# A change to a kernel

A Trainium2 kernel in raw Bass. Each change is traced through the code before it is run; then its result is given, and at the end why.

## The inputs

From the reference program:

~~~python
D_MODEL = 1024
BATCH = 1
SEQ = 256
DEPTH = 2
GRID_W = 64
CTX_LEN = 256
N_MIXERS = 2
GLA_HEADS = 4
GLA_DK = D_MODEL // 2
GLA_DV = D_MODEL
GLA_DK_HEAD = GLA_DK // GLA_HEADS
GLA_DV_HEAD = GLA_DV // GLA_HEADS
GLA_LOW_RANK = 16
GLA_GATE_NORM = 16.0
GLA_CHUNK = 64
ROPE_BASE = 10000.0
NA_HEADS = 16
NA_HEAD_DIM = D_MODEL // NA_HEADS
NA_KH = 8
NA_KW = 16
D_FF = 2816
CONV_W = 3
EPS = 1e-6
DEPTH_2 = 1
N_META = 16
D_MIX = D_MODEL
D_HYENA = D_MIX // 2
D_HGRN = D_MIX - D_HYENA
HYENA_ORDER = 2
SHORT_CONV = 3
FILTER_EMB = 33
FILTER_BANDS = (FILTER_EMB - 1) // 2
FILTER_HIDDEN = 64
DECAY_TARGET = 1e-2
FAST_DECAY_PCT = 0.3
SLOW_DECAY_PCT = 1.5
HGRN_HEAD_DIM = 128
HGRN_HEADS = D_HGRN // HGRN_HEAD_DIM
CHUNK = 64
N_GROUPS = 8
EXPERTS_PER_GROUP = 8
N_EXPERTS = N_GROUPS * EXPERTS_PER_GROUP
TOP_K = 2
D_EXPERT = D_MODEL // 2
MOE_BLOCK = 128
D_HYENA_PROJ = (HYENA_ORDER + 1) * D_HYENA
D_HGRN_PROJ = 5 * D_HGRN
D_IN_PROJ = D_HYENA_PROJ + D_HGRN_PROJ
def setup_inputs(seed=0):
    out = dict(first_inputs(seed))
    for name, value in second_inputs(seed + 1).items():
        if name != "x":
            out[name + "_2"] = value
    return out
def setup_inputs(seed=0):
    import zlib
    import numpy as np
    out = dict(_drawn_inputs(seed))
    spreads = {}
    factors = {'norm1_g': 3.395,
     'norm2_g': 3.411,
     'ffn_conv_b': 3.646,
     'gla_a_b': 3.18,
     'gla_norm_g': 5.121,
     'na_rpb': 7.567,
     'conv_b_2': 2.674,
     'filt_freq_2': 6.135,
     'hyena_norm_2': 5.34,
     'lb_fwd_2': 8.0,
     'lb_bwd_2': 8.0,
     'hgrn_norm_2': 6.954,
     'norm_mix_2': 3.166,
     'norm_ffn_2': 4.088,
     'norm_final_2': 5.642}
    for name, (base, spread) in spreads.items():
        noise = np.random.default_rng([zlib.crc32(name.encode()), seed]).standard_normal(out[name].shape)
        drawn = base * np.exp(spread * noise) if base else spread * noise
        out[name] = __import__('jax').numpy.asarray(drawn.astype(out[name].dtype))
    for name, factor in factors.items():
        out[name] = (out[name] * factor).astype(out[name].dtype)
    return out
~~~

## The kernel

This version passes the check below. Parts that the changes do not touch are left out, as marked.

~~~python
from contextlib import ExitStack
import numpy as np
import concourse.bass as bass
from concourse import mybir
F32 = mybir.dt.float32
F32R = mybir.dt.float32r
I32 = mybir.dt.int32
U32 = mybir.dt.uint32
ALU = mybir.AluOpType
ACT = mybir.ActivationFunctionType
AX_X = mybir.AxisListType.X
P = 128
D = 1024
DC = D // P
NT = 256
TT = 512
D_FF = 2816
FC = D_FF // P
HEADS = 4
# ... lines 20 to 22 left out
N_META = 16
T2 = N_META + NT
NFFT = 2 * T2
NF = T2 + 1
HY = 512
HC = HY // P
EMB, HID = 33, 64
NE, NG, EPG = 64, 8, 8
DE = 512
# ... lines 32 to 34 left out
WIN = 32
GE = P // 32
NGRP = NE // GE
EXTRA = (2 * NT - 1) // WIN
MIDDLE = NGRP // 2
KEY = 512
NSLOT = 8
# ... lines 42 to 47 stand in the diff
TTILE = [(0, 128), (128, 128), (256, T2 - 256)]
LATE_T = T2 - 32
# ... lines 50 to 61 left out
KA_N = 4 * 128
KG = {"perm": (0, 128), "cos": (128, 256), "sin": (384, 256), "scan": (640, 512)}
# ... lines 64 to 69 stand in the diff
ADA_AT = [ADA_EARLY + sum(ADA_BATCH[:b]) for b in range(len(ADA_BATCH) + 1)]
def first_block_slabs():
    out = []
    def add(kind, layer, index, kc, w, free, slot, after=None):
# ... lines 74 to 93 left out
    def cycled(kind, frees, order=None):
        wide(kind, [slot() for _ in frees], frees, order)
    ffn(0)
    cycled("na_w_qkv", [("na_q_mm", 4), ("na_q_mm", 8), ("na_k_mm", 4), ("na_k_mm", 8), ("na_v_mm", 8), ("na_v_mm", 16)])
    cycled("na_w_out", [("proj_mm", 12), ("proj_mm", 16)])
# ... lines 99 to 105 stand in the diff
    with ctx:
        def sb(name, shape, dt=F32):
# ... lines 108 to 116 left out
        S = Sems()
        pb = [ctx.enter_context(nc.psum_tensor(f"bank{i}", [P, 512], F32)) for i in range(8)]
# ... lines 119 to 122 left out
        sq = sb("sq", [P, 2, TT])
# ... lines 124 to 127 left out
        one1 = sb("one1", [P, P])
        eps = sb("eps", [P, 1])
# ... lines 130 to 136 left out
        def carve(start=0, tensor=None, limit=None):
            at = [start]
            flat = arena if tensor is None else tensor
            def take(*shape):
                n = int(np.prod(shape))
                v = flat[:, at[0]:at[0] + n]
                at[0] += n
                assert at[0] <= (limit or AW), (at[0], AW)
                if len(shape) == 2:
                    v = v.rearrange("p (a b) -> p a b", b=shape[1])
                if len(shape) == 3:
                    v = v.rearrange("p (a b c) -> p a b c", b=shape[1], c=shape[2])
                return v
            take.at = at
            return take
# ... lines 152 to 154 left out
        ident = ka[:, 0:128]
        in_chunk = [ka[:, 128:256], ka[:, 256:384]]
        striu = ka[:, 384:512]
# ... lines 158 to 193 left out
        def half(w, k):
# ... lines 195 to 220 left out
        zT = xflat[:, 0:DC * NT].rearrange("p (a b) -> p a b", b=NT)
# ... lines 222 to 225 left out
        y_cat, hy_u = t(DC, T2), t(12, T2)
# ... lines 227 to 234 left out
        t0 = carve(0)
# ... lines 236 to 248 left out
        u_tok, yf = t(3, HY), t(6, HY)
        t = carve()
        r_lg, r_t1, r_t2 = t(2, NG + NE), t(2, NE), t(2, NE)
        r_sm, r_oh, r_M = t(20, 2), t(6, 16), t(3, 2, NE)
        r_cnt, r_key, r_gate, r_kg, r_kx = t(7, NE), t(2, 2), t(2, 2), t(2, 2), t(2, 2)
        r_off, r_tab, r_cur, r_T = t(EXTRA), t(EXTRA + 1), t(1), t(4, P)
        assert t.at[0] <= DC * T2
        t = carve(DC * T2)
        z_tok, r_h2 = t(2, D), t(2, D)
        e_xw, y_at = t(2, DC, P), t.at[0]
        y_g = t(2, D)
# ... lines 260 to 269 stand in the diff
        place, place_r, landed, free, owner, count = [], [], [], [], {}, {}
        slot_of = [x[6] for x in slabs]
        for n, (_, _, _, kc, w, f, s, after) in enumerate(slabs):
# ... lines 273 to 294 left out
        e_slot = [arena[:, slot_at[0]:slot_at[0] + 4096], arena[:, slot_at[1]:slot_at[1] + 4096], ring[spec_ring[0]][:, :], hflat,
                  ring[spec_ring[1]][:, :], xflat, ring[out2_ring[0]][:, :], ring[out2_ring[1]][:, :]]
        ones_flat = ones[:, :, :].rearrange("p a b -> p (a b)")
        NINTH = NSLOT
# ... lines 299 to 306 stand in the diff
        block = ctx.enter_context(nc.Block())
# ... lines 308 to 326 left out
        seen = [0, 0]
# ... lines 328 to 341 left out
        def _(sp):
            sp.dma_start(xT[:, :, :], d["xT"].rearrange("p (c t) -> p c t", t=TT)).then_inc(S["xT_in"], 16)
            for n in range(len(slabs)):
                if free[n]:
                    sp.wait_ge(S[free[n][0]], free[n][1])
                if n == out2_slab:
                    sp.wait_ge(S["spec_mm"], 10)
                kc, w = slabs[n][3:5]
                sp.dma_start(place[n], d["slabs"][n, :, 0:kc * w].rearrange("p (c n) -> p c n", n=w)).then_inc(S[landed[n][0]], 16)
            weights = (d["w_gate_2"], d["w_up_2"], d["w_down_2"])
# ... lines 352 to 361 stand in the diff
                if n < NSLOT:
# ... lines 363 to 369 stand in the diff
            sp.wait_ge(S["tables"], 1)
            table = r_tab.bitcast(I32)
            n_extra = sp.value_load(table[0:1, EXTRA:EXTRA + 1], min_val=0, max_val=EXTRA)
            with sp.Fori(0, EXTRA) as j:
                with sp.If(j < n_extra):
                    e = sp.value_load(table[0:1, bass.ds(j, 1)], min_val=0, max_val=NE - 1)
                    sp.wait_ge(S["gu_mm"], GE * MIDDLE)
                    sp.wait_ge(S["down_mm"], GE * MIDDLE)
                    sp.wait_ge(S["x_done"], j + 1)
                    for part in range(3):
                        v = weights[part][bass.ds(e, 1), :, :].rearrange("o p n -> p (o n)")
                        sp.dma_start(e_slot[part], v).then_inc(S["x_in"], 16)
            sp.wait_ge(S["x_done"], n_extra + 1)
            for n in range(3 * GE * MIDDLE, 3 * NE):
                load(n)
            sp.wait_ge(S["out_set"], 1)
            sp.dma_start(out[0:P, :], r_h2[:, 0, :]).then_inc(S["stored"], 16)
            sp.wait_ge(S["stored"], 32)
        @block.gpsimd
        def _(pool):
            for i, n in ((0, 1024), (3, 512)):
                pool.memset(ones[:, i, :], 1.0 / n).then_inc(S["ones_set"], 1)
            pool.memset(one1[:, :], 1.0).then_inc(S["ones_set"], 1)
            pool.memset(ada_sc, 0.0).then_inc(S["zeroed"], 1)
            pool.memset(eps[:, :], EPS).then_inc(S["ones_set"], 1)
# ... lines 395 to 405 left out
                        pool.tensor_tensor(total, sq[:, q0 % 2, 0:T], sq[:, (q0 + 1) % 2, 0:T], ALU.add).then_inc(S["sq_used"], 2)
                    else:
                        pool.wait_ge(S["sq_used"], q0 + c)
                        pool.tensor_tensor(total, total, sq[:, (q0 + c) % 2, 0:T], ALU.add).then_inc(S["sq_used"], 1)
# ... lines 410 to 442 left out
            pool.wait_ge(S["sq_used"], norms["hyena"][0])
# ... lines 444 to 452 left out
            pool.wait_ge(S["o_mm"], A_O + HEADS)
# ... lines 454 to 459 stand in the diff
            def got(n):
                pe.wait_ge(S[landed[n][0]], landed[n][1])
                return place[n]
            def norm_chunk(name, c, chunks, bank, T, n):
# ... lines 464 to 467 left out
                mm(pb[bank][:, 0:T], ON[n], sq[:, (q0 + c) % 2, 0:T], start=c == 0, stop=c == chunks - 1).then_inc(S["sq_used"], 1)
# ... lines 469 to 471 left out
            def residual_norm(name, m, T):
                if m == DC - 1:
                    T = TT if name == "fin" else T
                    pe.wait_ge(S["sq_used"], norms[name][0] + DC - 1)
# ... lines 476 to 529 left out
            def ada_products(g, bank, o):
                w = got(ada_slab(g))
                for c in range(DC):
                    for j in range(4):
                        last = mm(bank[32 * j:32 * j + 32, o:o + P], ada_sc[:, c, :], w[:, c, P * j:P * j + P], start=c == 0, stop=c == DC - 1,
                                  skip_group_check=True)
# ... lines 536 to 687 left out
            for m in range(GLA_AHEAD):
                w = got(FIRST["gla_out"] + m // 4)
                for k in range(6):
                    mm(pb[m][:, :], w[:, k, 128 * (m % 4):128 * (m % 4) + 128], g_qk[:, 4 * (k % 2) + k // 2, :], start=k == 0, stop=False,
                       skip_group_check=True)
# ... lines 693 to 697 left out
            for m in range(DC):
# ... lines 699 to 701 left out
                for k in range(6 if m < GLA_AHEAD else 0, DC):
                    last = mm(pb[m % GLA_AHEAD][:, :], w[:, k, 128 * (m % 4):128 * (m % 4) + 128], g_qk[:, 4 * (k % 2) + k // 2, :], start=k == 0, stop=k == DC - 1,
                              skip_group_check=True)
# ... lines 705 to 747 left out
            def na_out(j):
# ... lines 749 to 758 left out
                for a in range(2):
                    last = mm(pb[j % 2][64 * a:64 * a + 64, 128:256], n_rs[:, (2 * j + a) % 6, 1:2].to_broadcast([P, 64]), ident, start=True, stop=True,
                              skip_group_check=True)
# ... lines 762 to 840 left out
            def head_scores(h):
# ... lines 842 to 846 left out
                for dr in range(2):
                    for tt in range(2):
                        o, t0 = P * (2 * dr + tt), P * tt
# ... lines 850 to 860 left out
                for dr in range(2):
                    for tt in range(2):
                        o, t0 = P * (2 * dr + tt), N_META + P * tt
# ... lines 864 to 874 left out
            def head_out(h):
# ... lines 876 to 881 left out
                for tt in range(2):
# ... lines 883 to 886 left out
                    for i, (c, dr, st) in enumerate(terms):
                        r0 = CH * (c % 2)
                        last = mm(bank[r0:r0 + CH, o:o + P], qe3[:, dr, CH * c:CH * c + CH], q_S[:, st, :], start=False, stop=i == len(terms) - 1,
                                  skip_group_check=True)
# ... lines 891 to 905 left out
            def spectrum(g):
# ... lines 907 to 912 left out
                for a, kt in enumerate(order):
                    r = 32 * (g % 4) if i < 4 else 0
                    rows = slice(r, r + 32) if kt == 2 else slice(0, P)
                    if i < 4:
                        last = mm(bank[:, :], dft_w(i, kt, r0=r), (f_hs if i < 2 else f_hd)[rows, od, kt, :], start=a == 0, stop=a == 2,
                                  skip_group_check=True)
# ... lines 919 to 966 left out
            for od in range(2):
                turn_b, dft_b, inv_b = HY_BANKS[od]
                for c in range(HC):
# ... lines 970 to 975 left out
                    for r in range(4):
                        last = mm(pb[turn_b[2]][32 * r:32 * r + 32, 128 * c:128 * c + 128], hy_u[:, c, LATE_T:T2], ident, start=True, stop=True,
                                  skip_group_check=True)
# ... lines 979 to 981 left out
                def late_tokens():
                    if not od:
                        pe.wait_ge(S["kd_cp"], A_KD + HEADS + 2)
                    for r, (i, ri) in enumerate(FOUR):
                        mm(pb[dft_b[i][ri]][:, :], dft_w(2 * ri + i, 2, r0=32 * r), u_tok[32 * r:32 * r + 32, 2, :], start=True, stop=False,
                           skip_group_check=True)
                def transform(i):
                    if i == 2:
                        pe.wait_ge(S["yf"], 3 * od + 1)
# ... lines 991 to 998 left out
                def back(i):
                    pe.wait_ge(S["yf"], 3 * od + i + 1)
                    m, tiles = (TAIL_M, (4,)) if i == 2 else (P, (i, 2 + i))
                    for c in range(HC):
                        if c == HC - 1 and i == 0 and not od:
                            pe.wait_ge(S["kd_cp"], A_KD + 2 * HEADS)
                        for n in tiles:
                            last = mm(pb[inv_b[c]][:, 0:T2], yf[0:m, n, 128 * c:128 * c + 128], w_inv[0:m, n, :], start=n == 0, stop=n == 4)
                        if i == 2:
                            last.then_inc(S["idft_mm"], 1)
# ... lines 1009 to 1014 left out
                back(1)
# ... lines 1016 to 1059 stand in the diff
                pe.wait_ge(S[name], before + 16 * use)
                return e_slot[s]
            def gather_mm(buf, hf, n):
                for c in range(4):
                    for i in range(2):
                        last = mm(pb[6 + hf][:, P * c:P * c + n], r_h2[:, i, 512 * hf + P * c:512 * hf + P * c + P], r_S[:, buf, i, 0:n],
                                  start=i == 0, stop=i == 1, skip_group_check=True)
                return last
            def sgt_turn(buf, n):
# ... lines 1069 to 1079 stand in the diff
                    last = pe.transpose(pb[2][:, 64 * a:64 * a + 64], e_hid[0:64, b, P * a:P * a + P], ident[0:64, 0:64])
                return last
# ... lines 1082 to 1085 left out
            def down(b, w):
                for a in range(2):
                    for half_ in range(2):
                        for q in range(4):
                            last = mm(pb[3 + b][32 * q:32 * q + 32, 0:256], e_hT[:, b, 64 * a + 32 * half_:64 * a + 32 * half_ + 32],
                                      w(2 * half_ + a, q), start=a + half_ == 0, stop=a + half_ == 2, skip_group_check=True)
                return last
            def combine_mm(buf, k, n):
# ... lines 1094 to 1106 stand in the diff
                    pe.wait_ge(S["z_add"], 4 * (g - 1))
                gather_mm(g % 2, hf, P).then_inc(S["xw_mm"], 1)
            def slots_turned(g):
                pe.wait_ge(S["S_set"], 2 * g + 2)
# ... lines 1111 to 1123 left out
            def expert(e):
                g, j, b = e // GE, e % GE, e % 2
                if j == 0 or e == 1:
                    pe.wait_ge(S["xw_cp0"], g + 1 + min(e, 1))
# ... lines 1128 to 1134 stand in the diff
                    gather(0, 1)
                    slots_turned(0)
# ... lines 1137 to 1188 left out
        def _(act):
# ... lines 1190 to 1195 left out
            def A(out, in_, func, **kw):
                if func in TABLE_OF:
                    tables(TABLE_OF[func])
                return act.activation(out, in_, func, **kw)
# ... lines 1200 to 1223 left out
                    A(o, b, func, **({} if scale is None else {"scale": scale(u)})).then_inc(S[evsem], 1)
# ... lines 1225 to 1302 left out
            def ffn(l, T):
                for i in range(FC):
# ... lines 1305 to 1314 left out
                    A(f_t1[:, i % 4, 0:T], pb[2 * i % 6][:, 0:T], ACT.Identity, bias=col("fcb", FC * l + i),
                      scale=col("fcw", (3 * l + 1) * FC + i)).then_inc(S["ffn_mid"], 1)
# ... lines 1317 to 1575 left out
            for h in range(HEADS):
                act.wait_ge(S["kd_tr"], A_KD + HEADS + 2 * (h // 2) + 2)
                o = 256 * (h % 2)
                A(y_cat[:, HC + h, N_META:T2], pb[6 + h // 2][:, o:o + 256], ACT.Copy, scale=col("hgn", h)).then_inc(S["kd_cp"], 1)
            for od in range(2):
                for i in range(3):
# ... lines 1582 to 1586 left out
                    A(u_tok[:, i, :], pb[HY_BANKS[od][0][i]][:, :], ACT.Copy).then_inc(S["u_cp"], 1)
# ... lines 1588 to 1611 stand in the diff
            def hidden_turned(b):
                return A(e_hT[:, b, :], pb[2][:, 0:P], ACT.Copy)
# ... lines 1614 to 1620 stand in the diff
                    act.wait_ge(S["comb_mm"], 4 * (g - 1))
                A(r_SgT[:, g % 2, :], pb[5][:, 0:256], ACT.Copy).then_inc(S["sgt_cp"], 1)
            def expert(e):
# ... lines 1624 to 1641 left out
                    act.wait_ge(S["comb_mm"], 4 * (g - 1))
# ... lines 1643 to 1650 stand in the diff
            n_extra = act.value_load(r_tab.bitcast(I32)[0:1, EXTRA:EXTRA + 1], min_val=0, max_val=EXTRA)
# ... lines 1652 to 1657 left out
            for e in range(GE * MIDDLE, NE):
                expert(e)
            tables(LOG_EXP)
# ... lines 1661 to 1669 stand in the diff
            act.wait_ge(S["stored"], 32)
        @block.vector
        def _(dve):
            steps = [0]
            w_count = [0]
            def step(ins):
                steps[0] += 1
                ins.then_inc(S["dve_step"], 1)
                dve.wait_ge(S["dve_step"], steps[0])
            TTn, STT, TS = dve.tensor_tensor, dve.scalar_tensor_tensor, dve.tensor_scalar
# ... lines 1680 to 1682 left out
            def norm_mod(name, k, T):
# ... lines 1684 to 1687 left out
                dve.sem_inc(S["norm_done"], 1)
# ... lines 1689 to 2121 left out
            for od in range(2):
                for i in range(3):
                    m = TAIL_F if i == 2 else P
                    dve.wait_ge(S["dft_mm"], 3 * od + i + 1)
                    if od + i:
                        dve.wait_ge(S["yf"], 3 * od + i)
# ... lines 2128 to 2130 left out
                    if od == 1 and i == 0:
                        dve.wait_ge(S["idft_mm"], HC)
# ... lines 2133 to 2145 left out
                    TTn(yi, t0_, t1_, ALU.add).then_inc(S["yf"], 1)
                for c in range(HC):
                    dve.wait_ge(S["idft_mm"], HC * od + c + 1)
# ... lines 2149 to 2151 left out
                    step(STT(out=v, in0=v, scalar=col("skip", HC * od + c), in1=pb[HY_BANKS[od][2][c]][:, 0:T2], op0=ALU.mult, op1=ALU.add))
# ... lines 2153 to 2175 stand in the diff
            gl = r_lg[:, :, 0:NG]
            def b8(x):
                return x.unsqueeze(2).to_broadcast([P, 2, 8])
# ... lines 2179 to 2192 left out
            def by_expert(k, o):
                return TTn(r_M[:, k, :, :].rearrange("p t (g e) -> p t g e", e=8), oh[0].unsqueeze(3).to_broadcast([P, 2, 8, 8]),
                           o.unsqueeze(2).to_broadcast([P, 2, 8, 8]), ALU.mult)
            by_expert(2, oh[3]).then_inc(S["route_M"], 1)
            by_expert(0, oh[1])
# ... lines 2198 to 2212 stand in the diff
                step(dve.reciprocal(sm[6], sm[5]))
                step(TTn(oh[5], oh[5], b8(sm[6]), ALU.mult))
# ... lines 2215 to 2217 left out
                step(TTn(sm[11], sm[7], sm[9], ALU.add))
                step(dve.reciprocal(sm[12], sm[11]))
# ... lines 2220 to 2231 stand in the diff
                    TS(r_Sg[:, buf, i, 0:n], iota[:, 0:n], kk[:, 0, i:i + 1], r_gate[:, 0, i:i + 1], ALU.is_equal, ALU.mult)
                    last = TS(r_T[:, 2 + i, 0:n], iota[:, 0:n], kk[:, 1, i:i + 1], r_gate[:, 1, i:i + 1], ALU.is_equal, ALU.mult)
                step(last)
                return TTn(r_Sg[:, buf, :, 0:n], r_Sg[:, buf, :, 0:n], r_T[:, 2:4, 0:n], ALU.add)
            def chosen(g):
                dve.wait_ge(S["S_set"], 2 * g)
                step(TS(r_kg, r_key, -float(KEY * GE * g), None, ALU.add))
                if g >= 2:
                    dve.wait_ge(S["xw_mm"], 2 * g)
                    dve.wait_ge(S["sgt_mm"], g - 1)
                choose(g % 2, P, r_kg).then_inc(S["S_set"], 1)
                weigh(g % 2, P, r_kg).then_inc(S["S_set"], 1)
# ... lines 2244 to 2250 stand in the diff
                i, hf = k // 2, k % 2
                z = z_tok[:, i, 512 * hf:512 * hf + 512]
# ... lines 2253 to 2279 left out
            def expert(e):
# ... lines 2281 to 2294 left out
                dve.wait_ge(S["down_mm"], e + 1)
                if j == 0 and g >= 2:
# ... lines 2297 to 2309 stand in the diff
                    tabs = extra_tables()
                if e >= 2 and e - 2 < EXTRA:
                    extra_entry(tabs, e - 2)
                if e - 2 == EXTRA:
                    dve.sem_inc(S["tables"], 1)
            added(MIDDLE - 1)
            n_extra = dve.value_load(r_tab.bitcast(I32)[0:1, EXTRA:EXTRA + 1], min_val=0, max_val=EXTRA)
            with dve.Fori(0, EXTRA) as j:
                with dve.If(j < n_extra):
# ... lines 2319 to 2322 left out
                    TS(r_kx, r_key, r_cur, None, ALU.subtract).then_inc(S["x_dve"], 1)
                    dve.wait_ge(S["x_dve"], 7 * j + X_KEY)
                    for i in range(2):
                        TS(r_S[:, 1, i, 0:WIN], iota[:, 0:WIN], r_kx[:, 0, i:i + 1], None, ALU.is_equal).then_inc(S["x_one"], 1)
                        TS(r_T[:, i, 0:WIN], iota[:, 0:WIN], r_kx[:, 1, i:i + 1], None, ALU.is_equal).then_inc(S["x_one"], 1)
                        TS(r_Sg[:, 1, i, 0:WIN], iota[:, 0:WIN], r_kx[:, 0, i:i + 1], r_gate[:, 0, i:i + 1], ALU.is_equal, ALU.mult).then_inc(S["x_one"], 1)
                        TS(r_T[:, 2 + i, 0:WIN], iota[:, 0:WIN], r_kx[:, 1, i:i + 1], r_gate[:, 1, i:i + 1], ALU.is_equal, ALU.mult).then_inc(S["x_one"], 1)
                    dve.wait_ge(S["x_one"], 8 * j + 8)
                    TTn(r_S[:, 1, :, 0:WIN], r_S[:, 1, :, 0:WIN], r_T[:, 0:2, 0:WIN], ALU.add)
# ... lines 2332 to 2338 stand in the diff
                    dve.wait_ge(S["x_pe"], 8 * j + X_DOWN)
# ... lines 2340 to 2350 left out
            for e in range(GE * MIDDLE, NE):
# ... lines 2352 to 2360 stand in the diff
        return np.pad(a, ((0, 0), (0, P - n)))
    parts = {"c2": np.stack([np.reshape(i["c"], (DC, P)), np.reshape(i["c_ctx"], (DC, P))], 1), "n1": i["norm1_g"], "n2": i["norm2_g"],
# ... lines 2363 to 2366 left out
    return np.ascontiguousarray(np.concatenate([c(parts[n], HID if n in ("fb1", "fb2", "ffr") else P) for n, _ in COLS]).T)
# ... lines 2368 to 2376 left out
def constants():
# ... lines 2378 to 2388 left out
    half = P // 2
# ... lines 2390 to 2436 left out
def kernel(**inputs):
# ... lines 2438 to 2443 left out
    w1 = np.asarray(i["gla_a_w1"][0], np.float32)
# ... lines 2445 to 2451 stand in the diff
        a[n] = i[n][0]
# ... lines 2453 to 2461 left out
~~~

## The check

Each version is built for the chip and then run in the instruction-level simulator with its race detector on. The run must end, and the outputs must be finite and agree with the reference within bounds. A version can fail by a data race, a semaphore race, a deadlock, NaN or inf, wrong values, a read of memory that it has not written, or a refusal by the build. The simulator fills memory that was never written with NaN and refuses most reads of bytes that still belong to an earlier tile.

## Change 1, to the kernel above

~~~diff
--- before.py
+++ after.py
@@ -42,6 +42,9 @@
 X_OFF, X_KEY, X_SET, X_XW, X_HID, X_Y, X_Z = range(1, 8)
 X_GATHER, X_GU, X_TURN, X_DOWN = range(1, 5)
 EPS = 1e-6
+Z_LOGITS, Z_TURNED, Z_RANKS, Z_COUNTS, GU_HALF = 2 * DC - 1, 2 * DC + 1, 2 * DC + 2, 2 * DC + 3, 2 * DC + 4
+def Z_ROWS(c):
+    return 2 * c
 LOG_EXP = "natural_log_exp_and_others"
 GATE_NORM = 16.0
 FT = [(0, 128), (128, 128), (256, NF - 256)]
@@ -64,6 +67,7 @@
 KG_N = 1152
 KR = {"desc": (0, 8), "eio": (8, NE), "iota": (8 + NE, P)}
 KR_N = 8 + NE + P
+KN_N = 256 + DC + D
 ADA_N = 6 * D // 512
 ADA_EARLY = 4
 ADA_BATCH = [2, 3, 3, 3, 3, 2, 2, 2]
@@ -99,7 +103,7 @@
     ffn(1)
     cycled("w_in_2", [("hy_mm", 4), ("hy_mm", 8), ("hy_mm", 12), ("hg_mm", 4), ("hg_mm", 8), ("hg_mm", 12), ("hg_v_mm", 6), ("hg_v_mm", 10)],
            [0, 1, 2, 4, 5, 3, 6, 7])
-    cycled("w_out_2", [("proj_mm", 19), ("proj_mm", 20)])
+    cycled("w_out_2", [("proj_mm", 20), ("proj_mm", 24)])
     return out
 def build(nc, d, out):
     ctx = ExitStack()
@@ -260,10 +264,14 @@
         r_S, r_Sg, r_SgT = t(2, 2, P), t(2, 2, P), t(2, 2 * P)
         e_sg, e_hid, e_hT = t(2, 256), t(2, 256), t(2, P)
         n_acc, n_rstd = t(2, 4), t(2, 2)
-        r_h2T = carve(y_at)(DC, NT)
+        z_ch = carve(y_at)(DC, NT)
+        first_xw = [e_xw[:, 0, :, 0:32].rearrange("p (q a) n -> p a q n", a=2)[:, a, :, :] for a in range(2)]
+        first_rows = e_xw[:, 1, 0:2, :].rearrange("p c n -> p (c n)")
+        sq_out = [x.rearrange("p a b -> p (a b)") for x in (e_sg, e_hid)]
         slot_at = [t.at[0], t.at[0] + 4096]
         t = carve(t.at[0] + 2 * 4096)
-        kr, wr, gains, late_free = t(KR_N), t(DC, NG + NE), t(2, D), t(512)
+        kr, wr, gains, late_free = t(KR_N), t(DC, NG + NE), t(KN_N), t(512)
+        gain_rows, gain_cols, gain_out = gains[:, 0:256], gains[:, 256:256 + DC], gains[:, 256 + DC:KN_N]
         def slot(n):
             return ring[n][:, :]
         slabs = first_block_slabs()
@@ -299,8 +307,8 @@
         ninth = [sq[:, 0, :], sq[:, 1, :], rstd[:, :], ones_flat, cols[:, 0:512], late_free, y_g[:, 1, 0:512], y_g[:, 1, 512:1024]]
         def slot_and_use(n):
             return (n, 1) if n < NSLOT else ((n - 1) % NSLOT, (n - 1) // NSLOT + 1)
-        first_free = [("gate_y", 6 * HEADS), ("gate_y", 6 * HEADS), ("yf", 6), ("idft_mm", 2 * HC), ("idft_mm", 2 * HC), ("z_mm", 4),
-                      ("proj_mm", 19), ("proj_mm", 20)]
+        first_free = [("gate_y", 6 * HEADS), ("gate_y", 6 * HEADS), ("yf", 6), ("idft_mm", 2 * HC), ("idft_mm", 2 * HC), ("route_pool", 2),
+                      ("proj_mm", 20), ("proj_mm", 24)]
         e_ring = {2: spec_ring[0], 4: spec_ring[1], 6: out2_ring[0], 7: out2_ring[1]}
         e_in = [(f"slab_in{e_ring[i]}", count[e_ring[i]]) if i in e_ring else (f"expert_in{i}", 0) for i in range(NSLOT)]
         sems = S
@@ -352,10 +360,9 @@
             def load(n):
                 if n == NINTH:
                     sp.wait_ge(S["hyena_y"], HC)
-                    sp.wait_ge(S["n_act"], 4)
                     for i, home in enumerate(ninth):
                         if i == 6:
-                            sp.wait_ge(S["h2_tr"], 5)
+                            sp.wait_ge(S["z_pe"], Z_ROWS(DC))
                         sp.dma_start(home, weights[n % 3][n // 3, :, 512 * i:512 * i + 512]).then_inc(S["xT_in"], 16)
                     return
                 s, use = slot_and_use(n)
@@ -363,7 +370,13 @@
                     sp.wait_ge(S[first_free[n][0]], first_free[n][1])
                 else:
                     o = n - NSLOT - (1 if n <= 2 * NSLOT else 0)
+                    if o == 0:
+                        sp.wait_ge(S["z_pe"], GU_HALF)
+                        sp.dma_start(e_slot[s][:, 0:2048], weights[n % 3][n // 3, :, 0:2048]).then_inc(S["route_in"], 16)
                     sp.wait_ge(S["gu_mm" if o % 3 < 2 else "down_mm"], o // 3 + 1)
+                    if o == 0:
+                        sp.dma_start(e_slot[s][:, 2048:4096], weights[n % 3][n // 3, :, 2048:4096]).then_inc(S[e_in[s][0]], 16)
+                        return
                 sp.dma_start(e_slot[s], weights[n % 3][n // 3, :, :]).then_inc(S[e_in[s][0]], 16)
             for n in range(3 * GE * MIDDLE):
                 load(n)
@@ -454,6 +467,10 @@
             pool.dma_start(kr, d["k_route"]).then_inc(S["route_in"], 16)
             pool.dma_start(wr, d["w_route"].rearrange("(c p) n -> p c n", p=P)).then_inc(S["route_in"], 16)
             pool.dma_start(gains, d["k_gains"]).then_inc(S["route_in"], 16)
+            pool.wait_ge(S["route_in"], 48)
+            pool.tensor_tensor(wr, wr, gain_cols.unsqueeze(2).to_broadcast([P, DC, NG + NE]), ALU.mult).then_inc(S["route_pool"], 1)
+            pool.wait_ge(S["idft_mm"], 2 * HC)
+            pool.tensor_copy(z_ch, zT).then_inc(S["route_pool"], 1)
         @block.tensor
         def _(pe):
             mm = pe.matmul
@@ -1016,44 +1033,47 @@
                 back(2)
             w2 = [got(FIRST["out2"] + hf) for hf in range(2)]
             TH = [(i, hf) for i in range(2) for hf in range(2)]
-            def residual_and_scan(b):
-                i, hf = TH[b]
-                t0 = N_META + P * i
-                for c in range(4):
-                    last = mm(pb[b][:, P * c:P * c + P], zT[:, 4 * hf + c, P * i:P * i + P], ident, start=c == 0, stop=False, skip_group_check=True)
-                last.then_inc(S["z_mm"], 1)
-                for k in range(4, DC):
-                    mm(pb[b][:, :], y_cat[:, k, t0:t0 + P], w2[hf][:, k, :], start=False, stop=False, skip_group_check=True)
-            residual_and_scan(0)
+            z_rows = [[pb[4], pb[7]], [pb[5], pb[1]]]
+            def channels(ct, ks):
+                o = NT * (ct % 2)
+                for k in ks:
+                    if ks[0] == 0 and ct == 0:
+                        pe.wait_ge(S["hyena_y"], k + 1)
+                    last = mm(pb[ct // 2][:, o:o + NT], w2[ct // 4][:, k, P * (ct % 4):P * (ct % 4) + P], y_cat[:, k, N_META:T2],
+                              start=k == 4, stop=k == 3, skip_group_check=True)
+                return last
+            def logits_and_rows(c):
+                pe.wait_ge(S["z_set"], c + 1)
+                mm(pb[6][0:NG + NE, 0:NT], wr[:, c, :], z_ch[:, c, :], start=c == 0, stop=c == DC - 1, skip_group_check=True).then_inc(S["z_pe"], 1)
+                for i in range(2):
+                    last = pe.transpose(z_rows[i][c // 4][:, P * (c % 4):P * (c % 4) + P], z_ch[:, c, P * i:P * i + P], ident)
+                last.then_inc(S["z_pe"], 1)
+            for ct in range(2):
+                channels(ct, range(4, DC))
             norm_sum("hyena", HC, 3, T2, 512)
-            for b in range(1, 4):
-                if b == 3:
+            for ct in range(2, DC):
+                if ct == 6:
                     pe.wait_ge(S["rstd_ready"], norms["hyena"][1] + 1)
-                residual_and_scan(b)
-            pe.wait_ge(S["hyena_y"], HC)
-            for b, (i, hf) in enumerate(TH):
-                t0 = N_META + P * i
-                for k in range(4):
-                    last = mm(pb[b][:, :], y_cat[:, k, t0:t0 + P], w2[hf][:, k, :], start=False, stop=k == 3, skip_group_check=True)
-                last.then_inc(S["proj_mm"], 1)
-            for b, (i, hf) in enumerate(TH):
-                pe.wait_ge(S["h2_set"], b + 6)
-                for c in range(4):
-                    last = pe.transpose(pb[4 + b][:, P * c:P * c + P], r_h2[:, i, 512 * hf + P * c:512 * hf + P * c + P], ident)
-                last.then_inc(S["h2_tr"], 1)
-            pe.wait_ge(S["route_in"], 48)
+                channels(ct, range(4, DC))
+            for ct in range(DC):
+                channels(ct, range(4)).then_inc(S["proj_mm"], 1)
+                if ct == 1:
+                    pe.wait_ge(S["route_pool"], 1)
+                if ct >= 3 and ct % 2:
+                    logits_and_rows(ct - 3)
+                    logits_and_rows(ct - 2)
+            for c in range(DC - 2, DC):
+                logits_and_rows(c)
+            pe.wait_ge(S["n_act"], 4)
             for i in range(2):
-                pe.wait_ge(S["h2T_act"], i + 1)
-                pe.wait_ge(S["h2T_dve"], i + 1)
-                for c in range(DC):
-                    last = mm(pb[0][:, 72 * i:72 * i + 72], r_h2T[:, c, P * i:P * i + P], wr[:, c, :], start=c == 0, stop=c == DC - 1)
-            last.then_inc(S["h2_tr"], 1)
+                last = pe.transpose(pb[6][:, 256 + 72 * i:256 + 72 * i + 72], r_T[0:NG + NE, i, :], ident[0:NG + NE, 0:NG + NE])
+            last.then_inc(S["z_pe"], 1)
             pe.wait_ge(S["route_M"], 1)
-            mm(pb[1][:, 0:128].rearrange("p (t e) -> p t e", e=NE), striu, r_M[:, 2, :, :], start=True, stop=False, skip_group_check=True)
-            mm(pb[1][:, 64:128], one1[:, :], r_M[:, 2, 0, :], start=False, stop=True, skip_group_check=True).then_inc(S["h2_tr"], 1)
+            mm(pb[2][:, 0:128].rearrange("p (t e) -> p t e", e=NE), striu, r_M[:, 2, :, :], start=True, stop=False, skip_group_check=True)
+            mm(pb[2][:, 64:128], one1[:, :], r_M[:, 2, 0, :], start=False, stop=True, skip_group_check=True).then_inc(S["z_pe"], 1)
             for j in range(2):
-                last = mm(pb[2][:, 0:64], one1[:, :], r_M[:, 2, j, :], start=j == 0, stop=j == 1)
-            last.then_inc(S["h2_tr"], 1)
+                last = mm(pb[2][:, 128:192], one1[:, :], r_M[:, 2, j, :], start=j == 0, stop=j == 1, skip_group_check=True)
+            last.then_inc(S["z_pe"], 1)
             def arrived(n):
                 s, use = slot_and_use(n)
                 name, before = e_in[s]
@@ -1069,11 +1089,13 @@
                 for i in range(2):
                     last = pe.transpose(pb[5][0:n, P * i:P * i + P], r_Sg[:, buf, i, 0:n], ident)
                 return last
-            def gate_up(b, x, w):
+            def gate_up(b, x, w, half=False):
                 for c in range(DC):
                     for q in range(4):
                         last = mm(pb[b][32 * q:32 * q + 32, 0:256], x[:, c, :], w[q // 2][:, c, 256 * (q % 2):256 * (q % 2) + 256],
                                   start=c == 0, stop=c == DC - 1, skip_group_check=True)
+                    if half and c == DC // 2 - 1:
+                        last.then_inc(S["z_pe"], 1)
                 return last
             def hid_turn(b):
                 for a in range(2):
@@ -1094,13 +1116,18 @@
                 i, hf = TH[k]
                 return mm(pb[(5, 6, 7, 5)[k]][:, :], r_SgT[0:n, buf, P * i:P * i + P], y_g[0:n, buf, 512 * hf:512 * hf + 512], start=True, stop=True)
             def gather_first():
-                pe.wait_ge(S["S_set"], 1)
-                for hf in range(2):
-                    for c in range(4):
-                        for i in range(2):
-                            last = mm(pb[3 + hf][:, P * c:P * c + 32], r_h2[:, i, 512 * hf + P * c:512 * hf + P * c + P], r_S[:, 0, i, 0:32],
-                                      start=i == 0, stop=i == 1, skip_group_check=True)
-                    last.then_inc(S["xw_mm"], 1)
+                pe.wait_ge(S["z_set"], DC + 1)
+                pe.wait_ge(S["h2_set"], 4)
+                for i in range(2):
+                    for q in range(4):
+                        last = mm(pb[3][32 * q:32 * q + 32, 0:256], r_S[:, 0, i, 0:32], r_h2[:, i, 256 * q:256 * q + 256], start=i == 0, stop=i == 1,
+                                  skip_group_check=True)
+                last.then_inc(S["xw_mm"], 1)
+                pe.wait_ge(S["z_set"], DC + 2)
+                for a in range(2):
+                    last = pe.transpose(pb[3][:, 256 + P * a:256 + P * a + P], first_rows[:, P * a:P * a + P], ident)
+                last.then_inc(S["xw_mm"], 1)
+                pe.wait_ge(S["n_act"], 13)
             def gather(g, hf):
                 pe.wait_ge(S["S_set"], 2 * g + 1)
                 if g >= 2:
@@ -1128,7 +1155,9 @@
                     pe.wait_ge(S["xw_cp1"], g + 1 + min(e, 1))
                 if e >= 2:
                     pe.wait_ge(S["hid"], e - 1)
-                gate_up(b, e_xw[:, g % 2, :, 32 * j:32 * j + 32], [arrived(3 * e + part).rearrange("p (c n) -> p c n", n=DE) for part in range(2)])\
+                if e == 3:
+                    pe.wait_ge(S["route_in"], 64)
+                gate_up(b, e_xw[:, g % 2, :, 32 * j:32 * j + 32], [arrived(3 * e + part).rearrange("p (c n) -> p c n", n=DE) for part in range(2)], e == 0)\
                     .then_inc(S["gu_mm"], 1)
                 if e == 0:
                     gather(0, 0)
@@ -1588,24 +1617,35 @@
             squares("hyena", HC, lambda c: hy_u[:, c, :], ("hy_z", HC, 1))
             root_factor("hyena", HC, 3, T2)
             tables(LOG_EXP)
-            for b in range(4):
-                i, hf = b // 2, b % 2
-                act.wait_ge(S["h2_set"], b + 1)
-                if b == 0:
-                    act.wait_ge(S["sq_used"], seen[0])
-                if b >= 2:
-                    act.wait_ge(S["n_act"], b - 1)
-                A(sq[:, hf, :], z_tok[:, i, 512 * hf:512 * hf + 512], ACT.Square, accum_out=n_acc[:, 0, b:b + 1]).then_inc(S["n_act"], 1)
-            act.wait_ge(S["h2_set"], 5)
-            A(n_rstd[:, 0, :], n_rstd[:, 0, :], ACT.Ln, bias=eps[:, 0:1], scale=1.0 / D).then_inc(S["n_act"], 1)
-            act.wait_ge(S["n_act"], 5)
+            z_rows = [[pb[4], pb[7]], [pb[5], pb[1]]]
+            def row_squares(hf):
+                for i in range(2):
+                    A(sq_out[i], z_rows[i][hf][:, :], ACT.Square, accum_out=n_acc[:, 0, 2 * hf + i:2 * hf + i + 1]).then_inc(S["n_act"], 1)
+            act.wait_ge(S["z_pe"], Z_ROWS(4))
+            row_squares(0)
+            act.wait_ge(S["n_act"], 2)
+            A(n_acc[:, 1, 0:2], n_acc[:, 0, 0:2], ACT.Identity, bias=eps[:, 0:1], scale=1.0 / D).then_inc(S["n_act"], 1)
+            act.wait_ge(S["z_pe"], Z_LOGITS)
+            A(r_T[0:NG + NE, 0:2, :], pb[6][0:NG + NE, 0:NT].rearrange("p (a n) -> p a n", n=P), ACT.Copy).then_inc(S["n_act"], 1)
+            act.wait_ge(S["z_pe"], Z_ROWS(DC))
+            row_squares(1)
+            act.wait_ge(S["n_act"], 6)
+            for i in range(2):
+                A(n_rstd[:, 0, i:i + 1], n_acc[:, 0, 2 + i:3 + i], ACT.Ln, bias=n_acc[:, 1, i:i + 1], scale=1.0 / D).then_inc(S["n_act"], 1)
+            act.wait_ge(S["n_act"], 8)
             A(n_rstd[:, 0, :], n_rstd[:, 0, :], ACT.Exp, scale=-0.5).then_inc(S["n_act"], 1)
+            act.wait_ge(S["n_act"], 9)
             for i in range(2):
-                act.wait_ge(S["h2_tr"], 2 * i + 1)
-                A(r_h2T[:, 0:4, P * i:P * i + P], pb[4 + 2 * i][:, :].rearrange("p (c n) -> p c n", n=P), ACT.Copy).then_inc(S["h2T_act"], 1)
+                for hf in range(2):
+                    A(r_h2[:, i, 512 * hf:512 * hf + 512], z_rows[i][hf][:, :], ACT.Copy, scale=n_rstd[:, 0, i:i + 1]).then_inc(S["h2_set"], 1)
             for i in range(2):
-                act.wait_ge(S["r_diff"], i + 1)
-                A(r_oh[:, 4 + i, :], r_oh[:, 4 + i, :], ACT.Exp).then_inc(S["r_exp"], 1)
+                for hf in range(2):
+                    A(z_tok[:, i, 512 * hf:512 * hf + 512], z_rows[i][hf][:, :], ACT.Copy).then_inc(S["n_act"], 1)
+            act.wait_ge(S["r_diff"], 2)
+            for k in range(2):
+                for i in range(2):
+                    v = r_oh[:, 4 + k, 8 * i:8 * i + 8]
+                    A(v, v, ACT.Exp, scale=n_rstd[:, 0, i:i + 1]).then_inc(S["r_exp"], 1)
             tables(ACT.Silu)
             def silu(b):
                 return A(e_sg[0:64, b, :], pb[b][0:64, 0:256], ACT.Silu)
@@ -1614,7 +1654,9 @@
             def gathered(g):
                 act.wait_ge(S["xw_mm"], 2 * g + 3)
                 n0 = 0 if g else 32
-                A(e_xw[:, g % 2, 0:4, n0:P], pb[6][:, :].rearrange("p (c n) -> p c n", n=P)[:, :, n0:P], ACT.Copy).then_inc(S["xw_cp0"], 1)
+                for c in range(4):
+                    last = A(e_xw[:, g % 2, c, n0:P], pb[6][:, P * c + n0:P * c + P], ACT.Copy, scale=gain_cols[:, c:c + 1])
+                last.then_inc(S["xw_cp0"], 1)
             def slots_turned(g):
                 act.wait_ge(S["sgt_mm"], g + 1)
                 if g >= 2:
@@ -1643,8 +1685,8 @@
                 for q in range(2):
                     A(y_g[32 * j:32 * j + 32, g % 2, 256 * q:256 * q + 256], pb[3 + b][32 * q:32 * q + 32, 0:256], ACT.Copy).then_inc(S["y_act"], 1)
             act.sem_inc(S["x_done"], 1)
-            act.wait_ge(S["xw_mm"], 1)
-            A(e_xw[:, 0, 0:4, 0:32], pb[3][:, :].rearrange("p (c n) -> p c n", n=P)[:, :, 0:32], ACT.Copy).then_inc(S["xw_cp0"], 1)
+            act.wait_ge(S["xw_mm"], 2)
+            A(first_xw[0], pb[3][:, 256:256 + P].rearrange("p (q n) -> p q n", n=32), ACT.Copy).then_inc(S["xw_cp0"], 1)
             for e in range(GE * MIDDLE):
                 expert(e)
             act.wait_ge(S["tables"], 1)
@@ -1661,9 +1703,9 @@
             for i in range(2):
                 act.wait_ge(S["z_add"], 4 * NGRP - 2 + 2 * i)
                 A(r_h2[:, i, :], z_tok[:, i, :], ACT.Square, accum_out=n_acc[:, 1, i:i + 1]).then_inc(S["n_act"], 1)
-                act.wait_ge(S["n_act"], 7 + 3 * i)
+                act.wait_ge(S["n_act"], 14 + 3 * i)
                 A(n_rstd[:, 1, i:i + 1], n_acc[:, 1, i:i + 1], ACT.Ln, bias=eps[:, 0:1], scale=1.0 / D).then_inc(S["n_act"], 1)
-                act.wait_ge(S["n_act"], 8 + 3 * i)
+                act.wait_ge(S["n_act"], 15 + 3 * i)
                 A(n_rstd[:, 1, i:i + 1], n_rstd[:, 1, i:i + 1], ACT.Exp, scale=-0.5).then_inc(S["n_act"], 1)
             act.wait_ge(S["out_set"], 2)
             act.dma_start(out[P:2 * P, :], r_h2[:, 1, :]).then_inc(S["stored"], 16)
@@ -2153,23 +2195,14 @@
                     TTn(v, v, hy_u[:, 4 * (od + 1) + c, :], ALU.mult).then_inc(S["hy_z"], 1)
             dve.wait_ge(S["hy_z"], 2 * HC)
             norm_plain("hyena", T2, HC, lambda c: y_cat[:, c, :], lambda c: hy_u[:, c, :], lambda c: col("hyn", c), "hyena_y")
-            for b in range(4):
-                i, hf = b // 2, b % 2
-                dve.wait_ge(S["proj_mm"], 2 * DC + b + 1)
-                dve.tensor_copy(z_tok[:, i, 512 * hf:512 * hf + 512], pb[b][:, :]).then_inc(S["h2_set"], 1)
-            dve.wait_ge(S["n_act"], 4)
-            TTn(n_rstd[:, 0, :], n_acc[:, 0, 0:4:2], n_acc[:, 0, 1:4:2], ALU.add).then_inc(S["h2_set"], 1)
+            dve.wait_ge(S["route_pool"], 2)
+            for ct in range(DC):
+                dve.wait_ge(S["proj_mm"], 2 * DC + ct + 2 - ct % 2)
+                v = z_ch[:, ct, :]
+                TTn(v, v, pb[ct // 2][:, NT * (ct % 2):NT * (ct % 2) + NT], ALU.add).then_inc(S["z_set"], 1)
             dve.wait_ge(S["route_in"], 48)
-            dve.wait_ge(S["n_act"], 6)
-            for b in range(4):
-                i, o = b // 2, 512 * (b % 2)
-                STT(out=r_h2[:, i, o:o + 512], in0=z_tok[:, i, o:o + 512], scalar=n_rstd[:, 0, i:i + 1], in1=gains[:, 0, o:o + 512],
-                    op0=ALU.mult, op1=ALU.mult).then_inc(S["h2_set"], 1)
-            for i in range(2):
-                dve.wait_ge(S["h2_tr"], 2 * i + 2)
-                dve.tensor_copy(r_h2T[:, 4:8, P * i:P * i + P], pb[5 + 2 * i][:, :].rearrange("p (c n) -> p c n", n=P)).then_inc(S["h2T_dve"], 1)
-            dve.wait_ge(S["h2_tr"], 5)
-            step(dve.tensor_copy(r_lg, pb[0][:, 0:144].rearrange("p (t e) -> p t e", e=NG + NE)))
+            dve.wait_ge(S["z_pe"], Z_TURNED)
+            step(dve.tensor_copy(r_lg, pb[6][:, 256:400].rearrange("p (t e) -> p t e", e=NG + NE)))
             desc = kr[:, 0:8].unsqueeze(1).to_broadcast([P, 2, 8])
             sm = [r_sm[:, i, :] for i in range(20)]
             oh = [r_oh[:, i, :].rearrange("p (t e) -> p t e", e=8) for i in range(6)]
@@ -2198,15 +2231,15 @@
             step(by_expert(1, oh[2]))
             TTn(oh[4], gl, b8(sm[0]), ALU.subtract).then_inc(S["r_diff"], 1)
             TTn(oh[5], oh[5], b8(sm[4]), ALU.subtract).then_inc(S["r_diff"], 1)
-            dve.wait_ge(S["h2_tr"], 6)
+            dve.wait_ge(S["z_pe"], Z_RANKS)
             eio, iota = kr[:, 8:8 + NE], kr[:, 8 + NE:8 + NE + P]
-            step(TTn(r_t2, pb[1][:, 0:128].rearrange("p (t e) -> p t e", e=NE), eio.unsqueeze(1).to_broadcast([P, 2, NE]), ALU.add))
+            step(TTn(r_t2, pb[2][:, 0:128].rearrange("p (t e) -> p t e", e=NE), eio.unsqueeze(1).to_broadcast([P, 2, NE]), ALU.add))
             ranks = r_T[:, 0:2, :].rearrange("p k (t e) -> p k t e", e=NE)
             step(TTn(ranks, r_t2.unsqueeze(1).to_broadcast([P, 2, 2, NE]), r_M[:, 0:2, :, :], ALU.mult))
             step(dve.tensor_reduce(r_key, ranks, AX_X, ALU.add))
             cnt = r_cnt[:, 0, :]
             def gates():
-                dve.wait_ge(S["r_exp"], 2)
+                dve.wait_ge(S["r_exp"], 4)
                 step(dve.tensor_reduce(sm[2], oh[4], AX_X, ALU.add))
                 step(dve.reciprocal(sm[3], sm[2]))
                 step(dve.tensor_reduce(sm[5], oh[5], AX_X, ALU.add))
@@ -2220,12 +2253,12 @@
                 step(TTn(sm[12], sm[12], sm[3], ALU.mult))
                 step(TTn(r_gate[:, 0, :], sm[12], sm[7], ALU.mult))
                 step(TTn(r_gate[:, 1, :], sm[12], sm[9], ALU.mult))
-            def choose(buf, n, kk):
+            def choose(buf, n, kk, n0=0):
                 for i in range(2):
-                    last = TS(r_T[:, i, 0:n], iota[:, 0:n], kk[:, 1, i:i + 1], None, ALU.is_equal)
+                    last = TS(r_T[:, i, n0:n], iota[:, n0:n], kk[:, 1, i:i + 1], None, ALU.is_equal)
                 step(last)
                 for i in range(2):
-                    last = STT(out=r_S[:, buf, i, 0:n], in0=iota[:, 0:n], scalar=kk[:, 0, i:i + 1], in1=r_T[:, i, 0:n], op0=ALU.is_equal, op1=ALU.add)
+                    last = STT(out=r_S[:, buf, i, n0:n], in0=iota[:, n0:n], scalar=kk[:, 0, i:i + 1], in1=r_T[:, i, n0:n], op0=ALU.is_equal, op1=ALU.add)
                 return last
             def weigh(buf, n, kk):
                 for i in range(2):
@@ -2244,7 +2277,8 @@
             def gathered(g):
                 dve.wait_ge(S["xw_mm"], 2 * g + 4)
                 n0 = 0 if g else 32
-                dve.tensor_copy(e_xw[:, g % 2, 4:8, n0:P], pb[7][:, :].rearrange("p (c n) -> p c n", n=P)[:, :, n0:P]).then_inc(S["xw_cp1"], 1)
+                TTn(e_xw[:, g % 2, 4:8, n0:P], pb[7][:, :].rearrange("p (c n) -> p c n", n=P)[:, :, n0:P],
+                    gain_cols[:, 4:8].unsqueeze(2).to_broadcast([P, 4, P - n0]), ALU.mult).then_inc(S["xw_cp1"], 1)
             def hidden(b):
                 return TTn(e_hid[0:64, b, :], e_sg[0:64, b, :], pb[b][64:128, 0:256], ALU.mult)
             def combined(k):
@@ -2297,13 +2331,17 @@
                     dve.wait_ge(S["comb_mm"], 4 * (g - 1))
                 for q in range(2, 4):
                     dve.tensor_copy(y_g[32 * j:32 * j + 32, g % 2, 256 * q:256 * q + 256], pb[3 + b][32 * q:32 * q + 32, 0:256]).then_inc(S["y_dve"], 1)
-            choose(0, P, r_key).then_inc(S["S_set"], 1)
+            choose(0, 32, r_key).then_inc(S["z_set"], 1)
+            step(choose(0, P, r_key, 32))
+            dve.sem_inc(S["S_set"], 1)
+            dve.wait_ge(S["xw_mm"], 1)
+            TTn(first_rows, pb[3][:, 0:256], gain_rows, ALU.mult).then_inc(S["z_set"], 1)
             dve.wait_ge(S["xw_mm"], 2)
-            dve.tensor_copy(e_xw[:, 0, 4:8, 0:32], pb[4][:, :].rearrange("p (c n) -> p c n", n=P)[:, :, 0:32]).then_inc(S["xw_cp1"], 1)
+            dve.tensor_copy(first_xw[1], pb[3][:, 256 + P:512].rearrange("p (q n) -> p q n", n=32)).then_inc(S["xw_cp1"], 1)
             gates()
             weigh(0, P, r_key).then_inc(S["S_set"], 1)
-            dve.wait_ge(S["h2_tr"], 7)
-            step(dve.tensor_copy(cnt, pb[2][:, 0:NE]))
+            dve.wait_ge(S["z_pe"], Z_COUNTS)
+            step(dve.tensor_copy(cnt, pb[2][:, 128:128 + NE]))
             for e in range(GE * MIDDLE):
                 expert(e)
                 if e == 1:
@@ -2332,7 +2370,8 @@
                     TTn(r_Sg[:, 1, :, 0:WIN], r_Sg[:, 1, :, 0:WIN], r_T[:, 2:4, 0:WIN], ALU.add).then_inc(S["x_dve"], 1)
                     dve.wait_ge(S["x_pe"], 8 * j + X_GATHER)
                     for hf in range(2):
-                        dve.tensor_copy(e_xw[:, 1, 4 * hf:4 * hf + 4, 0:WIN], pb[6 + hf][:, :].rearrange("p (c n) -> p c n", n=P)[:, :, 0:WIN])
+                        TTn(e_xw[:, 1, 4 * hf:4 * hf + 4, 0:WIN], pb[6 + hf][:, :].rearrange("p (c n) -> p c n", n=P)[:, :, 0:WIN],
+                            gain_cols[:, 4 * hf:4 * hf + 4].unsqueeze(2).to_broadcast([P, 4, WIN]), ALU.mult)
                     dve.tensor_copy(r_SgT[0:WIN, 1, :], pb[5][0:WIN, 0:256]).then_inc(S["x_dve"], 1)
                     dve.wait_ge(S["x_act"], 2 * j + 1)
                     hidden(1).then_inc(S["x_dve"], 1)
@@ -2352,9 +2391,9 @@
                 expert(e)
             added(NGRP - 1)
             for i in range(2):
-                dve.wait_ge(S["n_act"], 9 + 3 * i)
+                dve.wait_ge(S["n_act"], 16 + 3 * i)
                 dve.wait_ge(S["z_add"], 4 * NGRP - 2 + 2 * i)
-                STT(out=r_h2[:, i, :], in0=z_tok[:, i, :], scalar=n_rstd[:, 1, i:i + 1], in1=gains[:, 1, :], op0=ALU.mult, op1=ALU.mult).then_inc(S["out_set"], 1)
+                STT(out=r_h2[:, i, :], in0=z_tok[:, i, :], scalar=n_rstd[:, 1, i:i + 1], in1=gain_out, op0=ALU.mult, op1=ALU.mult).then_inc(S["out_set"], 1)
 def channel_columns(i):
     def c(a, n=P):
         a = np.asarray(a, np.float32).reshape(-1, n)
@@ -2445,7 +2484,8 @@
     a["gla_aw1"] = by_partition(np.concatenate([w1[0], np.zeros_like(w1[0]), w1[1]], 1)[None])[0]
     a["metaT"] = i["meta_tokens_2"].T
     a["cols"] = channel_columns(i)
-    a["k_gains"] = np.tile(np.stack([i["norm_ffn_2"][0], i["norm_final_2"]])[None], (P, 1, 1))
+    a["k_gains"] = np.concatenate([np.repeat(i["norm_ffn_2"][0].reshape(4, 256), 32, 0), i["norm_ffn_2"][0].reshape(DC, P).T,
+                                   np.tile(i["norm_final_2"][None], (P, 1))], 1)
     a["na_bias"] = bias_windows(i["na_rpb"][0])
     a["w_route"] = np.concatenate([i["w_router_group_2"][0], i["w_router_expert_2"][0].reshape(D, NE)], 1)
     for n in _FIRST:
~~~

### Trace

1. Diff inventory, in order.
 - Constants: Z_LOGITS 15, Z_TURNED 17, Z_RANKS 18, Z_COUNTS 19, GU_HALF 20; `KN_N`; `proj_mm` thresholds 20 and 24.
 - Layout: `z_ch` over `y_g`; `first_xw` and `first_rows` inside `e_xw`; `sq_out` over `e_sg`/`e_hid`; `gains` split in three.
 - SP: `first_free[5]` on `route_pool`, the ninth load, and a split load at o == 0.
 - Pool: scales `wr`, copies `zT` to `z_ch`.
 - PE: `channels` in banks 0 to 3, logits in bank 6, row transposes in banks 4, 5, 7, 1, ranks and counts both in bank 2, `gather_first` in bank 3, an increment at half of `gate_up`.
 - ACT: row squares, rstd, `r_h2`, `z_tok`, exp, gathered copies with gains.
 - DVE: residual add, logits copy, routing waits, split `choose`, gains, final waits.
 - Host: `k_gains` packed.

2. `z_ch = carve(y_at)(DC, NT)` takes 8·256 = 2048 elements, the size of `y_g = t(2, D)`. Ninth homes 6 and 7 are `y_g[:, 1, ...]`, which is `z_ch` channels 4 to 7. The new wait `z_pe >= Z_ROWS(DC)` = 16 means that the last transposes have read them. Closed by that wait. The other homes (`sq`, `rstd`, `ones`, `cols`, `late_free`) wait on `hyena_y` HC, and the squares no longer write `sq`.

3. `z_pe`: eight calls of `logits_and_rows` give 16, with the last logits matmul at 15. The transposes of logits give 17, ranks 18, counts 19, and half of expert 0's gate 20. All constants agree. `proj_mm` gains eight after 2·DC = 16, so 24. The DVE threshold `2 * DC + ct + 2 - ct % 2` is 18 for ct 0 and 1, and 24 for ct 6 and 7, so both halves of a bank are complete before the read.

4. `n_act`: two squares 2, Identity 3, logits copy 4, two squares 6, two Ln 8, Exp 9, four `z_tok` copies 13. The final Square makes 14, Ln 15, Exp 16, and the second tile 17, 18, 19. The waits 14+3i, 15+3i and 16+3i match. `sq_out` is rewritten only after `n_act >= 2`.

5. Source lifetime: does slot 5 overwrite `xflat` before the residual is copied? Pool reads `zT` in the copy that makes `route_pool` 2, and SP waits on 2. Pool waits on `route_in` 48 before touching `wr`, and PE waits on `route_pool` 1 before logits. The other arena tenants around `z_ch` while that copy runs are in omitted lines.

6. Now the projection by hand. Its order is `channels(0, 4..7)`, `channels(1, 4..7)`, the norm sum in bank 3, then `channels(2..7, 4..7)`, and later `channels(ct, 0..3)` for ct 0 to 7. The output is `pb[ct // 2][:, o:o + NT]` with `o = NT * (ct % 2)`: ct 0 is bank 0 columns 0 to 255, ct 1 is bank 0 columns 256 to 511. The flag is `start=k == 4` for every ct. The norm sum leaves bank 3 before ct 6, by the `rstd_ready` wait.

7. Is it harmless that two groups are open in one bank? The Trainium skill's PSUM page states that a starting matmul clears the written bits of the whole 2 KiB bank over the quadrants it writes, and that a later non-starting matmul overwrites where a bit is clear. Output here spans 128 partitions, so all quadrants are cleared.
 - `channels(0, 4..7)` sets the bits of columns 0 to 255 and leaves partial sums there.
 - `channels(1, ...)` at k = 4 has start and clears the whole bank's bits, columns 0 to 255 included. The data stays.
 - `channels(0, 0..3)` at k = 0 has start False, finds the bits clear and overwrites. The k = 4 to 7 sums are gone.
 - ct 1 keeps its bits and is right.
 
8. The same happens in the middle and at the end: ct 5 clears ct 4 in bank 2, and ct 7 clears ct 6 in bank 3. So ct 0, 2, 4, 6 lose the product of `y_cat[:, 4:8]`, half the contraction, for half the channels. `skip_group_check=True` removes the group check, so no refusal is expected from it. The removed code used `start=c == 0` only on the first of four column blocks in a bank and then added into all four; that works only with the bank-wide clear, so the simulator's model agrees with step 7.

9. Are the lost values visible? DVE adds `pb[ct // 2]` to `z_ch`, which feeds the logits, `z_tok` and the final output. The stale sums are replaced by finite numbers, so there is no NaN. Routing choices can shift as well.

10. Row banks: bank 1 receives rows for c >= 4 only after `z_set >= 5`, so DVE has finished ct 2 and 3. Banks 4, 5 and 7 held earlier inverse-transform data; some reading lines are omitted. ACT reads banks 4 and 5 at `z_pe` 8 while PE writes 7, 1 and 6. PE waits for `n_act` 4 before rewriting bank 6. `gather_first` ends on `n_act` 13 before banks 5 to 7 are reused.

11. Bank 2: DVE reads columns 0 to 127 after `z_pe` 18, while PE may still write counts into columns 128 to 191 of that bank with no wait between. Bytes are disjoint, but the PSUM page makes bank by quadrant the unit of collision. Likewise ACT (`pb[3][:, 256:384]`) and DVE (`pb[3][:, 384:512]`) both read bank 3 after `xw_mm` 2. Both are real hardware hazards. Whether they are reported depends on the detector's granularity and on timing, and the counts matmuls are very short.

12. Remaining pieces. `first_rows` occupies `e_xw[:, 1, 0:2, :]`, 256 elements, free until group 1. In `gather_first`, row block 32q holds channels 256q onward and transpose half a gives channel chunk 2q + a, matching the `(q a)` view of `first_xw`. Host gains repeat 4 rows 32 times, matching the blocks. The split load adds 16 to `route_in`, giving 64, and expert 3 waits on 64. Exp with scale rstd equals exp of the scaled logit difference, and `r_exp` reaches 4 as waited.

13. Weighing: the cleared bits of step 7 act on every schedule and corrupt a large part of the projection. The shared-bank accesses of step 11 are a second candidate, possible rather than certain to be reported. The forecast is finite outputs that disagree with the reference.

Verdict before the run: it gives wrong values (chance of passing: 6 in 100).

### Result

The version failed with a data race.

~~~text
PsumBankConflict: PSUM bank conflict (core 0): DVE READ(bank2) and the earlier PE WRITE(bank2) both use PSUM bank 2, partitions 0-31, and nothing orders them: the earlier instruction is PE instruction #7730 and engine DVE is only synchronized with PE instructions through #7728.
Prior Instruction I-9399 :  PE Matmult out=[dt.float32@bank2_set+128:[[512, 128], [1, 64]]] in=[dt.float32@s_arena_set+856:[[25080, 128], [1, 64]], dt.float32@s_one1_set:[[128, 128], [1, 128]]] start_tensor_calc=False stop_tensor_calc=True tile_size=(128, 128) tile_position=(0, 0)  update:S[z_pe]++1
Current Instruction I-18348 : DVE TensorTensor wait:S[z_pe]>=18 out=[dt.float32@s_arena_set+272:[[25080, 128], [1, 128]]] in=[dt.float32@bank2_set:[[512, 128], [1, 128]], dt.float32@s_arena_set+21396:[[25080, 128], [0, 2], [1, 64]]] op=AluOpType.add  update:S[dve_step]++1
~~~

## Trying a fix

Step 11 found it: the bank 2 read at z_pe 18 meets the counts matmul #7730, which makes 19; waiting for Z_COUNTS orders them. Step 11's bank 3 reads need ACT before DVE, through xw_cp0. Steps 6 to 8 need one start per projection bank.

~~~diff
--- before.py
+++ after.py
@@ -1041,5 +1041,5 @@
                         pe.wait_ge(S["hyena_y"], k + 1)
                     last = mm(pb[ct // 2][:, o:o + NT], w2[ct // 4][:, k, P * (ct % 4):P * (ct % 4) + P], y_cat[:, k, N_META:T2],
-                              start=k == 4, stop=k == 3, skip_group_check=True)
+                              start=k == 4 and ct % 2 == 0, stop=k == 3, skip_group_check=True)
                 return last
             def logits_and_rows(c):
@@ -2232,5 +2232,5 @@
             TTn(oh[4], gl, b8(sm[0]), ALU.subtract).then_inc(S["r_diff"], 1)
             TTn(oh[5], oh[5], b8(sm[4]), ALU.subtract).then_inc(S["r_diff"], 1)
-            dve.wait_ge(S["z_pe"], Z_RANKS)
+            dve.wait_ge(S["z_pe"], Z_COUNTS)
             eio, iota = kr[:, 8:8 + NE], kr[:, 8 + NE:8 + NE + P]
             step(TTn(r_t2, pb[2][:, 0:128].rearrange("p (t e) -> p t e", e=NE), eio.unsqueeze(1).to_broadcast([P, 2, NE]), ALU.add))
@@ -2338,4 +2338,5 @@
             TTn(first_rows, pb[3][:, 0:256], gain_rows, ALU.mult).then_inc(S["z_set"], 1)
             dve.wait_ge(S["xw_mm"], 2)
+            dve.wait_ge(S["xw_cp0"], 1)
             dve.tensor_copy(first_xw[1], pb[3][:, 256 + P:512].rearrange("p (q n) -> p q n", n=32)).then_inc(S["xw_cp1"], 1)
             gates()
~~~

The counts matmuls depend only on route_M, so waiting for 19 cannot deadlock. ACT raises xw_cp0 without needing the DVE copy, so bank 3 is read in turn. The even channel tile clears each bank; the odd one overwrites clear bits, and both then accumulate. No count changes. The remaining risk is another bank or arena conflict that rests on omitted lines and was hidden by the early stop. Chance of passing: 80 in 100.

The patched version stopped with an error in the simulator.

~~~text
RuntimeError: Attempt to update semaphore #128 route_in but it's being used by a software dma
~~~

### A second try, on top of the first

The bank 2 fault is gone; the run now stops at another fault of the change, which the first one hid. The message says that route_in is in use by a software DMA when another update reaches it. Pool issues the loads of kr, wr and gains, which raise route_in to 48. In load(n), n = 9 gives o = 9 - 8 - 1 = 0, and SP then issues the first half of expert 3's gate slab with an increment of 16 on the same route_in; expert 3 waits for 64. So one semaphore serves Pool's software DMAs and SP's hardware DMA. The repair has to count the half slab apart. The slot's own semaphore would mix two loads in one count, so a new name, half_in, waited for at 16, serves best. The waits for 48 stay.

~~~diff
--- before.py
+++ after.py
@@ -373,5 +373,5 @@
                     if o == 0:
                         sp.wait_ge(S["z_pe"], GU_HALF)
-                        sp.dma_start(e_slot[s][:, 0:2048], weights[n % 3][n // 3, :, 0:2048]).then_inc(S["route_in"], 16)
+                        sp.dma_start(e_slot[s][:, 0:2048], weights[n % 3][n // 3, :, 0:2048]).then_inc(S["half_in"], 16)
                     sp.wait_ge(S["gu_mm" if o % 3 < 2 else "down_mm"], o // 3 + 1)
                     if o == 0:
@@ -1157,5 +1157,5 @@
                     pe.wait_ge(S["hid"], e - 1)
                 if e == 3:
-                    pe.wait_ge(S["route_in"], 64)
+                    pe.wait_ge(S["half_in"], 16)
                 gate_up(b, e_xw[:, g % 2, :, 32 * j:32 * j + 32], [arrived(3 * e + part).rearrange("p (c n) -> p c n", n=DE) for part in range(2)], e == 0)\
                     .then_inc(S["gu_mm"], 1)
~~~

The half slab is the only load on half_in, so 16 means that it has landed, and the slot's semaphore still covers the other half. The change names z_pe, z_set and route_pool in printed lines with no declaration, so S likely makes half_in on demand. In printed lines it drops z_mm, h2_tr, h2T_act and h2T_dve, so four new names should fit the total. A later conflict in the routing or expert phase remains possible. Chance of passing: 83 in 100.

The patched version passed the check.

The patched version passes the check; it was not run on a chip. The run with the first patch got past the bank 2 read, and the last one bears out `half_in`, whose creation on demand was a guess at left-out lines. The patch cures the bank 2 fault and gives up the overlap of the ranks read with the counts matmuls; ranks in a bank of their own would keep it. The single start flag and the `xw_cp0` wait were not tested alone. The bank 3 reads needed an order, and either engine could have gone first; ACT before DVE was one choice.

## Why change 1 failed

The rule is that two engines on one PSUM bank and 32-partition quadrant must be ordered, even on different columns. The PSUM page of the Trainium skill states it. Before the change DVE also read the ranks without waiting for the counts, but the ranks lay in `pb[1]` and the counts in `pb[2]`, so no order was needed.

A chip is exposed as well: the page reports error 1004 and wrong read data when such accesses coincide. Whether these short ones do is not run.

The second fault has another rule: by its message, the simulator refuses a hardware DMA's update, here SP's, of a semaphore that it holds to be in use by a software DMA. In the printed lines the old loads on `route_in` all came from Pool; the change added one from SP. No run shows whether a chip would meet this fault.

The trace in hindsight. Step 11 found the exact pair, so the failure lies in its ending and in step 13. Step 11 says reporting "depends on the detector's granularity and on timing", and step 13 calls it "possible rather than certain". That no order exists could be read from the code, and a short duration does not supply one. Step 13 also ranked by certainty of damage, although wrong values appear only when outputs are compared, after the routing instructions have run.

Steps 7 and 8 name another fault, the start flag on both halves of a bank. By the PSUM page it stands. The patched version mends it, but no run shows its wrong values. Of step 11's bank 3 reads, the patched version orders ACT before DVE; no run shows a report of them either.

Step 12 adds the split load's 16 to `route_in` and gets 64. The sum is right, but the step did not ask who issues each load: Pool the first three, SP the fourth. The second run stopped on that.

To carry over. When a change packs two results into one PSUM bank, compare the semaphore value the reader waits for with the last matmul that writes any column of that bank in the same 32-partition quadrants. If a writer stands behind that value and no other wait orders the two, count it as a race whatever its length, and as met before any comparison of outputs. The same holds for any two engines on such a bank, two readers included. When a change adds a load to an existing semaphore, check which engine issues the others as well as the sum.
